# A change to a kernel

A Trainium2 kernel in Tile. Each change is traced through the code before it is run; then its result is given, and at the end why.

## The inputs

From the reference program:

~~~python
D_MODEL = 1024
BATCH = 1
SEQ = 2048
DEPTH = 1
DEC_BATCH = 8
DEC_SEQ = 4
PAST_LEN = 8192
PAGE_SIZE = 128
D_SSM = 512
SSM_GROUP = 16
N_GROUPS = D_SSM // SSM_GROUP
STATE_DIM = 64
N_HEADS = 8
N_KV = 2
HEAD_DIM = 64
Q_GROUP = N_HEADS // N_KV
D_ATTN = N_HEADS * HEAD_DIM
KV_DIM = N_KV * HEAD_DIM
WINDOW = 128
BLOCK = WINDOW
D_FF = 2816
CONV_W = 3
LN_EPS = 1e-5
ALPHA = (2 * DEPTH) ** 0.25
BETA = (8 * DEPTH) ** -0.25
D_IN = D_SSM + D_ATTN + 2 * KV_DIM + 2 * D_MODEL
SPLITS = [D_SSM, D_SSM + D_ATTN, D_SSM + D_ATTN + KV_DIM, D_SSM + D_ATTN + 2 * KV_DIM, D_SSM + D_ATTN + 2 * KV_DIM + D_MODEL]
kernel_name = 'hybrid_s5_swa_sink_convglu_deepnorm_step'
~~~

The reference program's inputs, by name, type and shape:

~~~text
x_prompt: float32 [1, 2048, 1024]
x_sample: float32 [8, 4, 1024]
cache_k_win: float32 [1, 8, 128, 2, 64]
cache_v_win: float32 [1, 8, 128, 2, 64]
state_ssm_re: float32 [1, 8, 32, 64]
state_ssm_im: float32 [1, 8, 32, 64]
state_ffn_conv: float32 [1, 8, 2, 2816]
w_in: float32 [1, 1024, 3328]
ssm_lam_re: float32 [1, 32, 64]
ssm_lam_im: float32 [1, 32, 64]
ssm_log_dt: float32 [1, 32]
ssm_b_re: float32 [1, 32, 64, 16]
ssm_b_im: float32 [1, 32, 64, 16]
ssm_c_re: float32 [1, 32, 16, 64]
ssm_c_im: float32 [1, 32, 16, 64]
ssm_d: float32 [1, 512]
w_glu: float32 [1, 512, 2048]
attn_sinks: float32 [1, 8]
w_attn_br: float32 [1, 512, 1024]
w_o: float32 [1, 1024, 1024]
ln1_g: float32 [1, 1024]
ln1_b: float32 [1, 1024]
w_up: float32 [1, 1024, 5632]
conv_w: float32 [1, 3, 2816]
conv_b: float32 [1, 2816]
w_down: float32 [1, 2816, 1024]
ln2_g: float32 [1, 1024]
ln2_b: float32 [1, 1024]
~~~

## The kernel

This version passes the check below. Parts that the changes do not touch are left out, as marked.

~~~python
import math
from contextlib import ExitStack
import concourse.bass as bass
import concourse.tile as tile
from concourse import mybir
from concourse._compat import with_exitstack
F32 = mybir.dt.float32
F32R = mybir.dt.float32r
I32 = mybir.dt.int32
AF = mybir.ActivationFunctionType
OP = mybir.AluOpType
PSUM = bass.MemoryType.PSUM
DRAM = bass.MemoryType.DRAM
DM, SEQ, TB = 1024, 2048, 512
NBLK = SEQ // TB
SPB = 1
DFF, NF = 2816, 22
NS = 32
WIN = 128
NEG = -1.0e30
ALPHA = 2.0 ** 0.25
SLOTS = 61
FU = 2
GROUPS = ((0, 12), (12, 22))
# ... lines 25 to 35 stand in the diff
GELU_A = 0.044715
GELU_S = math.sqrt(2.0 / math.pi)
def fills(fn):
    fn.fills = True
    return fn
class Background:
    def __init__(self):
        self.now = 0
        self.todo = []
        self.n = 0
    def add(self, at, fn, order=0):
        self.todo.append((self.now + at, -order, self.n, getattr(fn, "fills", False), fn))
        self.n += 1
    def chain(self, at, stages, gap=1):
        for i, fn in enumerate(stages):
            for f in fn if isinstance(fn, tuple) else (fn,):
                if f is not None:
                    self.add(at + i * gap, f, i)
    def tick(self):
        due = sorted((x for x in self.todo if x[0] <= self.now), key=lambda x: (x[3], x[0], x[1], x[2]))
        self.todo = [x for x in self.todo if x[0] > self.now]
        self.now += 1
        for x in due:
            x[4]()
    def drain(self):
        while self.todo:
            self.tick()
@with_exitstack
def tile_hybrid_layer(ctx: ExitStack, tc: tile.TileContext,
                      x_prompt, x_sample, cache_k, cache_v, st_re, st_im, st_conv,
                      w_in, lam_re, lam_im, log_dt, b_re, b_im, c_re, c_im, d_skip,
                      w_glu, sinks, w_br, w_o, ln1_g, ln1_b, w_up, conv_w, conv_b, w_down, ln2_g, ln2_b,
                      y_p, y_s, kwin_p, vwin_p, kwin_s, vwin_s, re_p, im_p, re_s, im_s, conv_p, conv_s):
    nc = tc.nc
    V, A, G, T, SP = nc.vector, nc.scalar, nc.gpsimd, nc.tensor, nc.sync
    const = ctx.enter_context(tc.tile_pool(name="const", bufs=1))
    pool = ctx.enter_context(tc.tile_pool(name="act", bufs=1))
    wp = ctx.enter_context(tc.tile_pool(name="wts", bufs=1))
    small = ctx.enter_context(tc.tile_pool(name="small", bufs=1))
    psum = ctx.enter_context(tc.tile_pool(name="psum", bufs=1, space=PSUM))
    dram = ctx.enter_context(tc.tile_pool(name="dram", bufs=1, space=DRAM))
    ctx.enter_context(tc.manual_schedule())
    cnt = [0]
    def uid(s):
        cnt[0] += 1
        return f"{s}_{cnt[0]}"
    def S(name, cols=512, dt=F32):
        return pool.tile([128, cols], dt, name=uid(name), tag="s", bufs=SLOTS)
    def P(name="ps", shape=(128, 512)):
        return psum.tile(list(shape), F32, name=uid(name), tag="p", bufs=8)
    def sm(name, cols, bufs=8):
        return small.tile([128, cols], F32, name=uid(name), tag=f"sm{cols}", bufs=bufs)
    def act(out, in_, func=AF.Identity, scale=1.0, bias=0.0, **kw):
        if func is AF.Identity and not isinstance(bias, bass.AP) and bias == 0.0 and not isinstance(scale, bass.AP):
            A.activation(out, in_, AF.Copy, scale=scale, **kw)
        else:
            A.activation(out, in_, func, scale=scale, bias=bias, **kw)
    def stt(out, a, s, b, op0, op1, eng=V, **kw):
        eng.scalar_tensor_tensor(out, a, s, b, op0=op0, op1=op1, **kw)
    def tt(out, a, b, op, eng=V):
        eng.tensor_tensor(out, a, b, op=op)
    def ts(out, a, s1, s2=None, op0=OP.mult, op1=None, eng=V):
        if op1 is None:
            eng.tensor_scalar(out, a, s1, None, op0=op0)
        else:
            eng.tensor_scalar(out, a, s1, s2, op0=op0, op1=op1)
    def u_cols(w, r0, kk, c0, m):
        return lambda t: [(t.rearrange("p (k m) -> p k m", k=kk),
                           w[r0:r0 + 128 * kk, c0:c0 + m].rearrange("(k p) m -> p k m", p=128))]
    def unit_src(key):
        k = key[0]
        if k == "u":
            return u_cols(w_in, key[1] * 256, 2, 0, 512)
        if k == "k":
            return u_cols(w_in, 0, 8, 1024, 128)
        if k == "v":
            return u_cols(w_in, 0, 8, 1152, 128)
        if k == "q":
            return lambda t: [(t.rearrange("p (k h m) -> p k h m", k=8, h=2)[:, :, h, :],
                               w_in[:, 512 + h * 256 + key[1] * 64:512 + h * 256 + key[1] * 64 + 64]
                               .rearrange("(k p) m -> p k m", p=128)) for h in range(2)]
        if k == "gs":
            return u_cols(w_in, 0, 8, 1280 + key[1] * 128, 128)
        if k == "ga":
            return u_cols(w_in, 0, 8, 2304 + key[1] * 128, 128)
        if k == "glu":
            return lambda t: [(t.rearrange("p (k h m) -> p k h m", k=4, h=2)[:, :, h, :],
                               w_glu[:, h * DM + key[1] * 128:h * DM + key[1] * 128 + 128]
                               .rearrange("(k p) m -> p k m", p=128)) for h in range(2)]
        if k == "br":
            return lambda t: [(t[64 * h:64 * h + 64].rearrange("p (k m) -> p k m", k=4),
                               w_br[256 * h:256 * h + 256, key[1] * 256:key[1] * 256 + 256]
                               .rearrange("(k p) m -> p k m", p=64)) for h in range(2)]
        if k == "wo":
            return u_cols(w_o, key[2] * 256, 2, key[1] * 512, 512)
        if k == "ua":
            return u_cols(w_up, 0, 8, key[1] * 128, 128)
        if k == "ug":
            return u_cols(w_up, 0, 8, DFF + key[1] * 128, 128)
        if k == "dn":
            return u_cols(w_down, (GROUPS[key[1]][0] + 2 * key[3]) * 128, 2, key[2] * 512, 512)
        raise KeyError(key)
    order = []
    for b in range(NBLK):
        order += [("u", i) for i in range(4)] + [("k",), ("v",)]
# ... lines 141 to 149 stand in the diff
                order += [("ua", f), ("ug", f)]
            order += [("dn", g, h, i) for h in range(2) for i in range((f1 - f0) // 2)]
    class Weights:
        def __init__(self):
            self.raw, self.ready = {}, {}
            self.pos = self.dmas = self.splits = 0
        def load_to(self, n):
            while self.dmas < min(n, len(order)):
                t = wp.tile([128, 1024], F32, name=uid("wr"), tag="wr", bufs=3)
                for d, s in unit_src(order[self.dmas])(t):
                    SP.dma_start(d, s)
                self.raw[self.dmas] = t
                self.dmas += 1
        def split_to(self, n, eng=None):
            while self.splits < min(n, len(order)):
                t = self.raw.pop(self.splits)
                hi = wp.tile([128, 1024], F32R, name=uid("wh"), tag="wh", bufs=4)
                lo = wp.tile([128, 1024], F32R, name=uid("wl"), tag="wl", bufs=4)
                act(hi, t)
                e = eng or (G if self.splits % 3 == 2 and self.splits > 24 else V)
                tt(lo, t, hi.bitcast(F32), OP.subtract, eng=e)
                self.ready[self.splits] = (hi, lo)
                self.splits += 1
        def ahead(self):
            self.load_to(self.pos + 4)
            self.split_to(self.pos + 3)
        def order_key(self):
            return order[self.pos - 1] if self.pos else None
        def get(self, key, held=0):
            assert order[self.pos] == key, (order[self.pos], key)
            i = self.pos
            self.pos += 1
            self.load_to(i + 4)
            self.split_to(i + min(3, 4 - held))
            return self.ready.pop(i)
    W = Weights()
    bg = Background()
    def ws_unit(hi, lo, kk, xh, xl, cols, psl=None, late=False, part=(0, None)):
        psl = psl or [P() for _ in cols]
        ops = [(k, w, x) for k in range(kk) for w, x in ((hi, xh), (hi, xl), (lo, xh))]
        if late:
            ops = ([(k, hi, xh) for k in range(kk)] + [(k, lo, xh) for k in range(kk)]
                   + [(k, hi, xl) for k in range(kk)])
        for i, (k, w, x) in list(enumerate(ops))[part[0]:part[1]]:
            for ps, (c0, n) in zip(psl, cols):
                T.matmul(ps[:, :n], w[:, k, :], x[k][:, c0:c0 + n], start=(i == 0), stop=(i == len(ops) - 1))
        return psl
    def tok_mm(ps, ah, al, wh, wl, first, last, m):
        T.matmul(ps[:m], ah, wh, start=first, stop=False)
        T.matmul(ps[:m], ah, wl, start=False, stop=False)
        T.matmul(ps[:m], al, wh, start=False, stop=last)
    def sample_mm(ps, a, wh, wl, first, last):
        if last:
# ... lines 203 to 206 left out
    def wide(n):
        t = [S("sp", 512, F32R) for _ in range((n + 7) // 8)]
# ... lines 209 to 247 left out
        ps = P()
# ... lines 249 to 256 left out
    for ct in range(4):
        for n in TABS:
            tabs[n, ct] = dram.tile([128, 512], F32, name=f"tab_{n}_{ct}")
# ... lines 260 to 266 left out
    def ssm_tables():
# ... lines 268 to 275 left out
        for r, src in enumerate((b_re, b_im)):
            SP.dma_start(bl4[:, r], src.rearrange("(a g) p c -> (g p) a c", g=2))
        cl = S("cl")
        for r, src in enumerate((c_re, c_im)):
# ... lines 280 to 432 left out
        def tile_steps(ct):
            A0, A1 = 4 * ct, 4 * ct + 4
# ... lines 435 to 438 left out
            def repeated(m, r, n):
                v = m[r][:, ct * 128:(ct + 1) * 128].rearrange("p (a c) -> p a c", c=16)
# ... lines 441 to 448 left out
            def into():
# ... lines 450 to 452 left out
                D.br = [S("brep"), S("brep")]
                for r in range(2):
                    act(xwv[r][:, :, 3, :], repeated(bm, r, 1)[:, :, 0, :])
                    act(D.br[r].rearrange("p (a s c) -> p a s c", s=4, c=16), repeated(bm, r, 4))
                cmul1(xwv[0][:, :, 0:3, :], xwv[1][:, :, 0:3, :], bm, pw3, 3,
                      D.s[:, 0:384].rearrange("p (a s c) -> p a s c", s=3, c=16))
            def out():
# ... lines 460 to 462 left out
                for r, nm in enumerate(("cr", "ci")):
                    made[nm, ct] = D.cw[r]
                    bg.add(2, lambda d=tabs[nm, ct], t=D.cw[r]: SP.dma_start(d, t))
            @fills
            def products():
                for r, nm in enumerate(("xr", "xi")):
# ... lines 469 to 473 left out
                    made[nm, ct] = o
                    bg.add(2, lambda d=tabs[nm, ct], t=o: SP.dma_start(d, t))
                D.ps = P()
                psv = D.ps.rearrange("p (a g t c) -> p a g t c", a=4, g=2, t=4)
                c0 = [c_[:, ct * 128:(ct + 1) * 128] for c_ in (cm[0], cneg)]
                for a in range(4):
                    for r in range(2):
                        T.matmul(psv[:, a, :, 0, :], D.br[r][:, a * 128:(a + 1) * 128], c0[r][:, a * 32:(a + 1) * 32],
                                 start=(r == 0), stop=(r == 1))
                    for r in range(2):
                        T.matmul(psv[:, a, :, 1:4, :], D.br[r][:, a * 128:(a + 1) * 128],
                                 D.cw[r].rearrange("p (a g t c) -> p a g t c", a=4, g=2, t=4)[:, a, :, 0:3, :],
                                 start=(r == 0), stop=(r == 1))
            def same():
# ... lines 488 to 497 left out
                made["tp", ct] = tp
                bg.add(2, lambda: SP.dma_start(tabs["tp", ct], tp))
                D.__dict__.clear()
            def phases():
# ... lines 502 to 514 left out
                made["er", ct], made["ei", ct] = er, ei
                bg.add(3, lambda: SP.dma_start(tabs["er", ct], er))
                bg.add(3, lambda: SP.dma_start(tabs["ei", ct], ei))
            return [into, out, products, same], phases
        steps = [(1, c_transposed)]
        gen = parameters()
        for i in range(5):
            steps.append((2 + i, lambda: next(gen, None)))
        steps.append((6, first_phases))
        for ct in range(4):
            fs, ph = tile_steps(ct)
            steps += [(CT0[ct] + i, f) for i, f in zip(TS, fs)]
            steps.append((CT0[ct] + TP, ph))
        return steps
# ... lines 529 to 531 left out
    def x_load(B, halves=(0, 1)):
# ... lines 533 to 538 left out
        if B.sp:
# ... lines 540 to 554 left out
        ps = P()
        for i in range(n):
            T.matmul(ps[:, 0:128], ident, mask[:, 0, :], start=True, stop=True)
    def x_split(B, k):
        if B.sp and k == 0:
            B.xs = wide(8)
        ps = P()
# ... lines 562 to 564 left out
        hi, lo = S("xh", 544, F32R), S("xl", 544, F32R)
        act(hi[:, 0:512], ps)
        tt(lo[:, 0:512], ps, hi[:, 0:512].bitcast(F32), OP.subtract)
        if B.sp:
            p2 = P()
            transpose_to(p2[:, 0:32], B.xin[4, h][0:32, c * 128:(c + 1) * 128], 32)
            act(hi[:, 512:544], p2[:, 0:32])
            act(B.xs[k][:, 0:32], p2[:, 0:32])
            tt(lo[:, 512:544], p2[:, 0:32], hi[:, 512:544].bitcast(F32), OP.subtract)
            tt(B.xs[k][:, 32:64], p2[:, 0:32], hi[:, 512:544].bitcast(F32), OP.subtract)
        B.xh[k], B.xl[k] = hi, lo
    def split(B, src, scale=None, name="z", own=None):
        n = 512 if own is not None else B.n
        hi, lo = S(name + "h", 544, F32R), S(name + "l", 544, F32R)
        if scale is None:
            act(hi[:, 0:n], src[:, 0:n])
            tt(lo[:, 0:n], src[:, 0:n], hi[:, 0:n].bitcast(F32), OP.subtract)
        else:
            act(hi[:, 0:n], src[:, 0:n], scale=scale)
            stt(lo[:, 0:n], src[:, 0:n], scale, hi[:, 0:n].bitcast(F32), OP.mult, OP.subtract)
# ... lines 585 to 588 left out
        return hi, lo
    def ssm_chain(B, ct):
        C = Blk()
        C.t = {}
        def load(names):
            for n in names:
                if B.b == 0:
                    C.t[n] = made.pop((n, ct))
                else:
                    C.t[n] = S("tb" + n)
                    SP.dma_start(C.t[n], tabs[n, ct])
        def load_in():
            load(("xr", "xi", "er", "ei"))
        def load_out():
            load(("cr", "ci", "tp"))
        @fills
        def s0():
            ps = P()
            for a in range(4):
                g = 8 * ct + 2 * a
                transpose_to(ps[:, a * 128:(a + 1) * 128], uT[:, g:g + 2].rearrange("p g s c -> p (g s c)"), 128)
            C.u = S("uP", 544)
            C.w = 136 if B.sp else 128
            C.uv = C.u[:, 0:4 * C.w].rearrange("p (a k) -> p a k", a=4)
            act(C.uv[:, :, 0:128], ps.rearrange("p (a k) -> p a k", a=4))
            if B.sp:
                ps = P()
                for a in range(4):
                    transpose_to(ps[:, a * 8:(a + 1) * 8], B.usT[ct][0:8, a * 128:(a + 1) * 128], 8)
                act(C.uv[:, :, 128:136], ps[:, 0:32].rearrange("p (a k) -> p a k", a=4))
        na = 1 if B.sp else 2
        @fills
        def s1():
            C.x = []
            for h in range(4 // na):
                ps = P()
                xv = ps[:, 0:2 * na * C.w].rearrange("p (a r k) -> p a r k", a=na, r=2)
                for a in range(na):
                    for r, n in enumerate(("xr", "xi")):
# ... lines 628 to 633 left out
        def s2():
            C.m = []
            if B.sp:
                C.xs = sm("xs", 64, 4)
                xs = C.xs.rearrange("p (r a k) -> p a r k", r=2, a=4)
            for h in range(2):
# ... lines 640 to 642 left out
                for i in range(0, 2, na):
# ... lines 644 to 646 left out
                    if B.sp:
# ... lines 648 to 651 left out
        def s3():
            for h in range(2):
                t1, t2, v1, v2 = C.m[h]
                for a in range(2):
                    gp = 4 * ct + 2 * h + a
# ... lines 657 to 659 left out
        def s4():
            C.h = []
            for h in range(2):
# ... lines 663 to 665 left out
                gp = 4 * ct + 2 * h
# ... lines 667 to 675 left out
        def s5():
# ... lines 677 to 683 left out
                T.matmul(o, hv[:, a % 2, 1, 0:128], C.t["ci"][:, sl], start=False, stop=True)
            C.y = ps
            if B.sp:
                ps = P()
                ops = ((lambda a: C.uv[:, a, 128:136], "tp"), (lambda a: B.h0[:, 0, 4 * ct + a, :], "cr"),
                       (lambda a: B.h0[:, 1, 4 * ct + a, :], "ci"))
                for i, (lhs, n) in enumerate(ops):
                    for a in range(4):
                        T.matmul(ps[32 * a:32 * a + 8, 0:128], lhs(a), C.t[n][:, a * 128:(a + 1) * 128],
                                 start=(i == 0), stop=(i == 2))
                C.ysp = ps
        def s6():
            C.yk = S("yk")
            act(C.yk.rearrange("p (t g c) -> p g t c", t=4, c=16), C.y.rearrange("p (g t c) -> p g t c", t=4, c=16))
            if B.sp:
                C.yks = S("yks")
                for a in range(4):
                    act(C.yks[0:8].rearrange("p (t a g c) -> p a g t c", t=4, a=4, g=2)[:, a],
                        C.ysp[32 * a:32 * a + 8, 0:128].rearrange("p (g t c) -> p g t c", t=4, c=16))
                sl = slice(4 * ct, 4 * ct + 4)
                h0, hn = B.h0, B.hn
                f = lambda r: a4[:, r, sl][:, :, None].to_broadcast([128, 4, 8])
                t1 = sm("hs", 32, 2)[:, :].rearrange("p (a b) -> p a b", a=4)
                for r in range(2):
                    xs = C.xs[:, r * 32:(r + 1) * 32].rearrange("p (a b) -> p a b", a=4)
                    tt(t1, h0[:, r, sl, :], f(0), OP.mult)
                    tt(hn[:, r, sl, :], t1, xs, OP.add)
                    tt(t1, h0[:, 1 - r, sl, :], f(1), OP.mult)
                    tt(hn[:, r, sl, :], hn[:, r, sl, :], t1, OP.add if r else OP.subtract)
        @fills
        def s7():
            ps = P()
            for t in range(4):
                transpose_to(ps[:, t * 128:(t + 1) * 128], C.yk[:, t * 128:(t + 1) * 128], 128)
            C.yt = ps
            if B.sp:
                ps = P()
                for t in range(4):
                    transpose_to(ps[:, t * 8:(t + 1) * 8], C.yks[0:8, t * 128:(t + 1) * 128], 8)
                C.yts = ps
        def s8():
            n = B.n
            y = S("y", 544)
            act(y[:, 0:512].rearrange("p (k t) -> p t k", t=4), C.yt.rearrange("p (t k) -> p t k", t=4))
            if B.sp:
                act(y[:, 512:544], C.yts[:, 0:32])
            q = S("yq", 544)
            act(q[:, 0:n], y[:, 0:n], AF.Square)
            stt(q[:, 0:n], q[:, 0:n], 1.0 / GELU_A, y[:, 0:n], OP.add, OP.mult)
            C.yy, C.q = y, q
        def s9():
            n, y, q = B.n, C.yy, C.q
            act(q[:, 0:n], q[:, 0:n], AF.Tanh, scale=GELU_S * GELU_A)
# ... lines 737 to 743 stand in the diff
        mk = mask[:, 2:4] if first else mask[:, 0:2]
        mk = mk.rearrange("p a k -> p (a k)")
        @fills
        def a0():
            C.s = [P(), P()]
            for j in range(4):
                o = C.s[j // 2][:, (j % 2) * 256:(j % 2) * 256 + 256]
                q = B.q[j][kv][:, qb * 128:(qb + 1) * 128]
                ks = slice(qb * 128, qb * 128 + 256)
                T.matmul(o, q, kh[kv][:, ks], start=True, stop=False)
                T.matmul(o, q, kl[kv][:, ks], start=False, stop=True)
        def a1():
            C.p = [S("pp"), S("pp")]
            C.nm = sm("nm", 4)
            for j in range(4):
                h = 4 * kv + j
                V.tensor_tensor_reduce(out=C.p[j // 2][:, (j % 2) * 256:(j % 2) * 256 + 256],
                                       in0=C.s[j // 2][:, (j % 2) * 256:(j % 2) * 256 + 256], in1=mk,
                                       scale=-0.125, scalar=nsk[:, h:h + 1], op0=OP.add, op1=OP.min,
                                       accum_out=C.nm[:, j:j + 1])
            C.es = sm("es", 4)
            tt(C.es, C.nm, sk[:, 4 * kv:4 * kv + 4], OP.add)
        def a2():
            C.sum = sm("su", 4)
            for j in range(4):
                o = C.p[j // 2][:, (j % 2) * 256:(j % 2) * 256 + 256]
                act(o, o, AF.Exp, scale=-1.0, bias=C.nm[:, j:j + 1], accum_out=C.sum[:, j:j + 1])
            act(C.es, C.es, AF.Exp)
            tt(C.sum, C.sum, C.es, OP.add)
            V.reciprocal(C.sum, C.sum)
        def a3():
            for j in range(4):
                o = C.p[j // 2][:, (j % 2) * 256:(j % 2) * 256 + 256]
                ts(o, o, C.sum[:, j:j + 1], eng=G)
        @fills
        def a4_():
            C.t = [P(), P()]
            for kt in range(2):
                for j in range(4):
                    o = (j % 2) * 256 + kt * 128
                    transpose_to(C.t[kt][:, j * 128:(j + 1) * 128], C.p[j // 2][:, o:o + 128], 128)
            B.pt[qb, kv] = [S("pt"), S("pt")]
            for kt in range(2):
                act(B.pt[qb, kv][kt], C.t[kt])
            C.__dict__.clear()
        @fills
        def a6():
            if kv == 1:
                B.ops[qb] = P()
                for h in range(2):
                    r = slice(64 * h, 64 * h + 64)
                    pt = B.pt.pop((qb, h))
                    for kt in range(2):
# ... lines 797 to 809 left out
    def sample_consts(B):
        B.h0 = small.tile([128, 2, 16, 8], F32, name="h0", tag="h0", bufs=1)
        B.hn = small.tile([128, 2, 16, 8], F32, name="hn", tag="hn", bufs=1)
        hl_, sl = S("h0l"), S("sl")
        for r, src in enumerate((st_re, st_im)):
# ... lines 815 to 819 left out
        for i, (r0, n) in enumerate(parts):
# ... lines 821 to 831 left out
        B.ms = small.tile([128, 192], F32, name="msm", tag="msm", bufs=1)
# ... lines 833 to 837 left out
        B.srow = small.tile([128, 2, 2], F32, name="srow", tag="srow", bufs=1)
        B.qs = small.tile([128, 8, 4, 4], F32, name="qs", tag="qs", bufs=1)
        B.kvs = small.tile([128, 2, 32], F32, name="kvs", tag="kvs", bufs=1)
# ... lines 841 to 844 left out
        ps = P()
# ... lines 846 to 853 left out
        ps = P()
        for i, (r0, n) in enumerate(parts):
            transpose_to(ps[:, r0:r0 + n], cl[0:n, i * 128:(i + 1) * 128], n)
        act(csi.rearrange("p b j f -> p (b j f)"), ps[:, 0:352])
    def sample_chain(B):
# ... lines 859 to 872 left out
        def c1():
# ... lines 874 to 887 left out
            for i, dst in enumerate((kwin_s, vwin_s)):
# ... lines 889 to 892 left out
        def c2():
            st = [P(), P()]
            for b in range(8):
                for kv in range(2):
                    r = slice(64 * kv, 64 * kv + 64)
                    T.matmul(st[kv][:, b * 16:b * 16 + 16], C.kt[b // 4][r, (b % 4) * 128:(b % 4) * 128 + 128],
                             B.qs[r, b].rearrange("p j t -> p (j t)"), start=True, stop=True)
            for kv in range(2):
                r = slice(64 * kv, 64 * kv + 64)
                T.matmul(st[kv][0:32, 128:256], B.kvs[r, 0, :], B.qs[r].rearrange("p b j t -> p (b j t)"),
                         start=True, stop=True)
            C.a, C.b = S("sa"), S("sb")
            for kv in range(2):
                act(C.a[:, kv * 128:(kv + 1) * 128], st[kv][:, 0:128])
                act(C.b[0:32, kv * 128:(kv + 1) * 128], st[kv][0:32, 128:256])
        @fills
        def c4():
# ... lines 910 to 913 left out
            C.p = S("sp")
# ... lines 915 to 940 left out
        def c8():
# ... lines 942 to 957 left out
            for j in range(4):
                if j not in B.oh:
                    B.oh[j], B.ol[j] = S("oh", 544, F32R), S("ol", 544, F32R)
                hi = B.oh[j][:, 512:544].rearrange("p (t b) -> p t b", t=4)
                lo = B.ol[j][:, 512:544].rearrange("p (t b) -> p t b", t=4)
                act(hi, ov[:, j])
                tt(lo, ov[:, j], hi.bitcast(F32), OP.subtract)
            B.ready += 1
            C.__dict__.clear()
        return [c0, None, c1, c2, c4, c6, c8]
    def sample_state_out(B):
        for r, dst in enumerate((re_s, im_s)):
# ... lines 970 to 975 left out
    def ln_part(B, i, h):
        m = rows(B, i)
        if h == 0:
            B.st[i] = small.tile([128, 2, 6], F32, name=uid("st"), tag="st", bufs=6)
        V.bn_stats(B.st[i][:m, h, :], B.z[i][h][:m, 0:512])
    def ln_stats(B, i):
        m = rows(B, i)
        st = B.st.pop(i)
        mv = sm("mv", 2)
        rs = sm("rs", 2)
        V.bn_aggr(mv[:m], st[:m])
# ... lines 987 to 1024 left out
    def ln2_last(B, i):
        st, mv, rs, z = B.st.pop(i), sm("mv", 2), sm("rs", 2), B.z.pop(i)
        V.bn_aggr(mv, st)
# ... lines 1028 to 1034 left out
    def new_block(b):
        B = Blk()
        B.b, B.t0, B.sp, B.last = b, b * TB, b == SPB, b == NBLK - 1
        B.n = 544 if B.sp else 512
        B.ready = 0
        B.cols = [(0, 256), (256, 288)] if B.sp else [(0, 512)]
        B.nt = 5 if B.sp else 4
        B.xh, B.xl, B.gyh, B.gyl, B.oh, B.ol, B.ops, B.pt = {}, {}, {}, {}, {}, {}, {}, {}
        B.q, B.st, B.xin, B.xk = {}, {}, {}, {}
        return B
    def body(B, nxt):
        n, cols = B.n, B.cols
        segs = [(i, c0, min(c, 512 - c0)) for i, (c0, c) in enumerate(cols)]
        ups = [P() for _ in range(B.nt)]
        for i in range(4):
            hi, lo = (w.rearrange("p (k m) -> p k m", k=2) for w in W.get(("u", i), 0 if B.b else max(0, 3 - i)))
            for kk in range(2):
# ... lines 1052 to 1055 left out
                for s in range(4):
                    tok_mm(ups[s], B.xh[k][:, s:512:4], B.xl[k][:, s:512:4], hi[:, kk], lo[:, kk],
                           k == 0, k == 7, 128)
                if B.sp:
                    sample_mm(ups[4], B.xs[k], hi[:, kk], lo[:, kk], k == 0, k == 7)
            if i == 3:
                for s in range(4):
                    (act if s % 2 else V.tensor_copy)(uT[:, :, s, :], ups[s].rearrange("p (g c) -> p g c", c=16))
                if B.sp:
# ... lines 1065 to 1068 left out
                    B.usT = [S("usT") for ct in range(4)]
                    def spread():
                        for ct in range(4):
                            for s in range(4):
                                SP.dma_start(B.usT[ct][0:8].rearrange("p (g s c) -> p g s c", s=4, c=16)[:, :, s, :],
                                            us[8 * s:8 * s + 8, ct * 128:(ct + 1) * 128]
# ... lines 1075 to 1078 left out
        def full(key, kk=8):
            hi, lo = (w.rearrange("p (k m) -> p k m", k=kk) for w in W.get(key))
            ps = ws_unit(hi, lo, kk, B.xh, B.xl, cols)
# ... lines 1082 to 1086 left out
            V.tensor_copy(vt[:, 0, :], vt[:, 4, :])
        ps = full(("k",))
        for i, c0, c in segs:
            sl = slice(128 + c0, 128 + c0 + c)
            for h in range(2):
                for r in range(2):
                    act(kh[h][64 * r:64 * r + 64, sl], ps[i][64 * h:64 * h + 64, 0:c])
            for h in range(2):
                r = slice(64 * h, 64 * h + 64)
                for o in (r, slice(64 - 64 * h, 128 - 64 * h)):
                    tt(kl[h][o, sl], ps[i][r, 0:c], kh[h][r, sl].bitcast(F32), OP.subtract)
        if B.last:
            kx = S("kx")
            act(kx[:, 0:128], ps[0][:, 384:512])
        if B.sp:
            act(B.kvs[:, 0, :], ps[1][:, 256:288])
        bg.tick()
        ps = full(("v",))
        vr = S("vr", 544)
        for i, c0, c in segs:
            act(vr[:, c0:c0 + c], ps[i][:, 0:c])
        if B.sp:
            act(B.kvs[:, 1, :], ps[1][:, 256:288])
        @fills
        def value_rows():
            ps = P()
            for i in range(4):
                transpose_to(ps[:, i * 128:(i + 1) * 128], vr[:, i * 128:(i + 1) * 128], 128)
            act(vt[:, 1:5, :].rearrange("p a d -> p (a d)"), ps)
        bg.add(1, value_rows)
        bg.tick()
        def query(j):
            ps = full(("q", j))
            B.q[j] = [S("q", 512, F32R) for _ in range(2)]
            for i, c0, c in segs:
                for h in range(2):
                    r, o = (slice(64 * x, 64 * x + 64) for x in (h, 1 - h))
                    act(B.q[j][h][r, c0:c0 + c], ps[i][r, 0:c])
                for h in range(2):
                    r, o = (slice(64 * x, 64 * x + 64) for x in (h, 1 - h))
                    tt(B.q[j][h][o, c0:c0 + c], ps[i][r, 0:c], B.q[j][h][r, c0:c0 + c].bitcast(F32), OP.subtract)
            if B.sp:
                act(B.qs[:, :, j, :], ps[1][:, 256:288].rearrange("p (t b) -> p b t", t=4))
            bg.tick()
        if B.b:
            for j in range(4):
                query(j)
        if B.last:
            t = S("kwo")
            ps = P()
            transpose_to(ps[:, 0:128], kx[:, 0:128], 128)
            act(t[:, 0:128], ps[:, 0:128])
            G.dma_start(kwin_p.rearrange("w h d -> w (h d)"), t[:, 0:128])
            G.dma_start(vwin_p.rearrange("w h d -> w (h d)"), vt[:, 4, :])
        def attention(at):
# ... lines 1142 to 1148 stand in the diff
        for j in range(8):
            if B.b == 0 and j == QP:
                for i in range(4):
                    query(i)
                attention(TA)
            ps = full(("gs", j))
            t = S("gs", 544)
            for p_, (c0, c) in zip(ps, cols):
                act(t[:, c0:c0 + c], p_[:, 0:c], AF.Tanh, scale=0.5)
            gs.append(t)
            bg.tick()
        ta = {}
        def gate_a(j):
            ps = full(("ga", j))
            t = S("ta", 544)
            for p_, (c0, c) in zip(ps, cols):
# ... lines 1165 to 1181 stand in the diff
                act(t[:, c0:c0 + c], b_[:, 0:c], AF.Tanh, scale=0.5)
                stt(t[:, c0:c0 + c], t[:, c0:c0 + c], 1.0, a_[:, 0:c], OP.add, OP.mult)
            stt(gs[j][:, 0:n], gs[j][:, 0:n], 1.0, t[:, 0:n], OP.add, OP.mult)
            bg.tick()
        B.gyh.clear()
        B.gyl.clear()
        if B.sp:
            sample_state_out(B)
        B.z = {}
# ... lines 1191 to 1199 stand in the diff
                j = 2 * jj + h
                ps = ws_unit(hi[:, :, h], lo[:, :, h], 4, B.oh, B.ol, cols)
                if h:
                    W.ahead()
                t = ta.pop(j)
                for p_, (c0, c) in zip(ps, cols):
                    stt(t[:, c0:c0 + c], t[:, c0:c0 + c], 1.0, p_[:, 0:c], OP.add, OP.mult)
                stt(t[:, 0:n], gs[j][:, 0:n], 0.5, t[:, 0:n], OP.mult, OP.add)
                mh[j], ml[j] = split(B, t, 0.5, "mg", ms[j])
                gs[j] = None
            bg.tick()
            if jj == 2:
                for i in range(B.nt):
                    z = [S("xr"), S("xr")]
                    for h in range(2):
                        sl = slice(h * 512, (h + 1) * 512)
                        if i < 4:
                            SP.dma_start(z[h], x_prompt[B.t0 + i * 128:B.t0 + (i + 1) * 128, sl])
                        else:
# ... lines 1219 to 1226 stand in the diff
        bg.drain()
        def wo_mm(ps, i, hi, lo, k0):
            m = rows(B, i)
            c0 = i * 128
            for kk in range(2):
                k = k0 + kk
                if i == 4:
                    sample_mm(ps, ms[k], hi[:, kk], lo[:, kk], k == 0, k == 7)
                else:
                    tok_mm(ps, mh[k][:, c0:c0 + m], ml[k][:, c0:c0 + m], hi[:, kk], lo[:, kk], k == 0, k == 7, m)
        def lower_rows(z, ps, m):
            if m == 32:
                tt(z[:32, 0:512], z[:32, 0:512], ps[32:64], OP.add)
        def wo_evict(ps, i, h):
            m = rows(B, i)
            z = B.z[i][h]
            stt(z[:m, 0:512], z[:m, 0:512], ALPHA, ps[:m], OP.mult, OP.add)
            lower_rows(z, ps, m)
            ln_part(B, i, h)
        g1t, b1t = bcast(ln1_g, "g1t"), bcast(ln1_b, "b1t")
        acc = [P() for _ in range(B.nt)]
        for i in range(4):
            hi, lo = (w.rearrange("p (k m) -> p k m", k=2) for w in W.get(("wo", 0, i)))
            for t in range(B.nt):
                wo_mm(acc[t], t, hi, lo, 2 * i)
            bg.tick()
        W.load_to(W.pos + 4)
        W.split_to(W.pos + 3)
        for t in range(B.nt):
            if t == 4:
                W.split_to(W.pos + 4)
            wo_evict(acc[t], t, 0)
        acc = {}
        four = [[w.rearrange("p (k m) -> p k m", k=2) for w in W.get(("wo", 1, i), i)] for i in range(4)]
        x1h = {k: S("x1h", 544, F32R) for k in range(8)}
        x1l = {k: S("x1l", 544, F32R) for k in range(8)}
        tps = {}
        scales = {}
        def ln_scale(i):
            scales[i] = ln_stats(B, i)
        def ln1(i):
            m = rows(B, i)
            rs = scales.pop(i)
            z = B.z[i]
            act(z[1][:m, 0:512], z[1][:m, 0:512], AF.Identity, scale=rs[:m, 0:1], bias=rs[:m, 1:2])
            ts(z[0][:m, 0:512], z[0][:m, 0:512], rs[:m, 0:1], rs[:m, 1:2], op0=OP.mult, op1=OP.add)
        def x1_transpose(i):
            m = rows(B, i)
            for k in range(8):
                src = B.z[i][k // 4][:m, (k % 4) * 128:(k % 4) * 128 + 128]
                if i == 4:
                    if k == 0:
                        tps[4] = P()
# ... lines 1280 to 1291 left out
        def x1_evict(half):
# ... lines 1293 to 1298 left out
            f = [S("x1f") for _ in range(4)]
# ... lines 1300 to 1324 left out
        for t in ([0, 4, 1] if B.sp else [0, 1]):
# ... lines 1326 to 1331 left out
        if B.sp:
# ... lines 1333 to 1350 left out
        if B.sp:
            for fn in x1_evict(2):
                fn()
# ... lines 1354 to 1358 left out
        def ffn_tail(f, pa, meanwhile):
            ae = S("ae", 544)
            G.tensor_copy(ae[:, 0:2], cc[:, :, f])
            for i, c0, c in segs:
                act(ae[:, 2 + c0:2 + c0 + c], pa[i][:, 0:c])
# ... lines 1364 to 1369 left out
            if B.sp:
# ... lines 1371 to 1373 left out
                act(ex[:, 16:48], pa[1][:, 256:288])
# ... lines 1375 to 1386 left out
        def ffn_gate(f, pg, meanwhile):
            c_ = fst.c
            for p_, (c0, c) in zip(pg, cols):
# ... lines 1390 to 1393 left out
        def first_units():
            units = [(n_, f) for f in range(2) for n_ in ("ua", "ug")]
            w = [[x.rearrange("p (k m) -> p k m", k=8) for x in W.get(key, i)] for i, key in enumerate(units)]
            if B.sp:
                halves = cols
# ... lines 1399 to 1405 left out
            def half0(i, late=False, part=(0, None)):
                if not B.sp and v0[i] is None:
                    pv_[i] = [P()]
                    v0[i], v1[i] = pv_[i][0][:, 0:256], pv_[i][0][:, 256:512]
                ws_unit(*w[i], 8, x1h, x1l, halves[0:1], v0[i:i + 1], late=late, part=part)
            def half1(i, late=False):
                if B.sp:
                    v1[i] = P()
                    pv_[i] = [v0[i], v1[i]]
                ws_unit(*w[i], 8, x1h, x1l, halves[1:2], v1[i:i + 1], late=late)
# ... lines 1416 to 1422 left out
            for i in (2, 3):
                if i == FU:
                    x1_transpose(2)
                    x1_transpose(3)
                    for fn in x1_evict(1):
                        fn()
# ... lines 1429 to 1436 left out
        for g, (f0, f1) in enumerate(GROUPS):
            if B.sp:
                hs.update(zip(range(f0, f1), wide(f1 - f0)))
            if g == 1 and nxt is not None and nxt.sp:
                steps = sample_consts(nxt)
                for at in (1, 6, 9):
                    bg.add(at, lambda: next(steps, None))
            if g == 0:
                first_units()
            for f in range(f0 or 2, f1):
                wa = [w.rearrange("p (k m) -> p k m", k=8) for w in W.get(("ua", f))]
                pa = ws_unit(*wa, 8, x1h, x1l, cols)
                ffn_tail(f, pa, W.ahead)
                bg.tick()
                wg = [w.rearrange("p (k m) -> p k m", k=8) for w in W.get(("ug", f))]
                pg = ws_unit(*wg, 8, x1h, x1l, cols)
                hh[f], hl[f] = ffn_gate(f, pg, W.ahead)
                bg.tick()
            if g == 1:
                x1h.clear()
                x1l.clear()
# ... lines 1458 to 1499 left out
                if outer:
                    four = [get(nu - 4 + i, i) for i in range(4)]
                    for t in range(B.nt):
                        for i in range(4):
                            dn_mm(t, nu - 4 + i, four[i])
                        dn_evict(t)
                        ln2_last(B, t)
                    del four
            hh.clear()
            hl.clear()
            hs.clear()
        if nxt is not None:
            nxt.tb = bg.now
        if not B.last:
            for t in range(B.nt):
                n0, n1, n2 = ln2_chain(B, t)
                bg.add(0, n0)
                bg.add(t, n1)
                bg.add(t + 1, n2)
    def last_states():
        ps = P()
        for r in range(2):
            transpose_to(ps[0:16, r * 128:(r + 1) * 128], hc[:, r, :], 128)
        t = S("hco")
        act(t[0:16, 0:256], ps[0:16, 0:256])
        for r, dst in enumerate((re_p, im_p)):
            G.dma_start(dst.rearrange("(a g) p -> a (g p)", g=2), t[0:16, r * 128:(r + 1) * 128])
        ps = P()
        transpose_to(ps[0:44, 0:128], cc.rearrange("p j f -> p (j f)"), 128)
        t = S("cco")
        act(t[0:44, 0:128], ps[0:44, 0:128])
        G.dma_start(conv_p.rearrange("j (f p) -> (j f) p", p=128), t[0:44, 0:128])
        co = conv_s.rearrange("b j (f p) -> (b j f) p", p=128)
        cs2 = cso.rearrange("p b j f -> p (b j f)")
        for r0, m in ((0, 128), (128, 128), (256, 96)):
            ps = P()
            transpose_to(ps[0:m, 0:128], cs2[:, r0:r0 + m], 128)
            t = S("cso")
            act(t[0:m, 0:128], ps[0:m, 0:128])
            G.dma_start(co[r0:r0 + m], t[0:m, 0:128])
    B = new_block(0)
    x_quarter(B, 0)
    W.load_to(1)
    x_quarter(B, 1)
    W.load_to(2)
    x_load(B, (1,))
    W.load_to(3)
    vector_loads()
    x_split(B, 0)
    x_split(B, 1)
    warm_up(10)
    for at, step in ssm_tables():
        bg.add(at, step)
# ... lines 1553 to 1564 stand in the diff
    bg.drain()
_INS = ['x_prompt', 'x_sample', 'cache_k_win', 'cache_v_win', 'state_ssm_re', 'state_ssm_im', 'state_ffn_conv',
        'w_in', 'ssm_lam_re', 'ssm_lam_im', 'ssm_log_dt', 'ssm_b_re', 'ssm_b_im', 'ssm_c_re', 'ssm_c_im', 'ssm_d',
        'w_glu', 'attn_sinks', 'w_attn_br', 'w_o', 'ln1_g', 'ln1_b', 'w_up', 'conv_w', 'conv_b', 'w_down',
        'ln2_g', 'ln2_b']
_OUTS = [(1, 2048, 1024), (8, 4, 1024), (1, 1, 128, 2, 64), (1, 1, 128, 2, 64), (1, 8, 128, 2, 64),
         (1, 8, 128, 2, 64), (1, 1, 32, 64), (1, 1, 32, 64), (1, 8, 32, 64), (1, 8, 32, 64),
         (1, 1, 2, 2816), (1, 8, 2, 2816)]
def build(nc):
    aps = {}
    shapes = {'x_prompt': (1, 2048, 1024), 'x_sample': (8, 4, 1024), 'cache_k_win': (1, 8, 128, 2, 64),
              'cache_v_win': (1, 8, 128, 2, 64), 'state_ssm_re': (1, 8, 32, 64), 'state_ssm_im': (1, 8, 32, 64),
              'state_ffn_conv': (1, 8, 2, 2816), 'w_in': (1, 1024, 3328), 'ssm_lam_re': (1, 32, 64),
              'ssm_lam_im': (1, 32, 64), 'ssm_log_dt': (1, 32), 'ssm_b_re': (1, 32, 64, 16),
              'ssm_b_im': (1, 32, 64, 16), 'ssm_c_re': (1, 32, 16, 64), 'ssm_c_im': (1, 32, 16, 64),
              'ssm_d': (1, 512), 'w_glu': (1, 512, 2048), 'attn_sinks': (1, 8), 'w_attn_br': (1, 512, 1024),
              'w_o': (1, 1024, 1024), 'ln1_g': (1, 1024), 'ln1_b': (1, 1024), 'w_up': (1, 1024, 5632),
              'conv_w': (1, 3, 2816), 'conv_b': (1, 2816), 'w_down': (1, 2816, 1024), 'ln2_g': (1, 1024),
              'ln2_b': (1, 1024)}
    args = []
    for name in _INS:
        ap = nc.dram_tensor(f"in_{name}", shapes[name], F32, kind="ExternalInput").ap()
        args.append(ap if name == 'x_sample' else ap[0])
    for i, shape in enumerate(_OUTS):
        ap = nc.dram_tensor(f"out_{i}", shape, F32, kind="ExternalOutput").ap()
        for _ in range({0: 1, 1: 0, 2: 2, 3: 2, 6: 2, 7: 2, 10: 2}.get(i, 1)):
            ap = ap[0]
        args.append(ap)
    with tile.TileContext(nc) as tc:
        tile_hybrid_layer(tc, *args)
def kernel(**inputs):
    import numpy as np
    import concourse.bacc as bacc
    from concourse.bass_utils import run_bass_kernel_spmd
    nc = bacc.Bacc("TRN2", target_bir_lowering=False, num_devices=1)
    build(nc)
    arrays = {f"in_{name}": np.ascontiguousarray(inputs[name]) for name in _INS}
    r = run_bass_kernel_spmd(nc, [arrays], core_ids=[0])
    return tuple(r.results[0][f"out_{i}"] for i in range(len(_OUTS)))
~~~

## The check

Each version is built for the chip and then run in the instruction-level simulator with its race detector on. The run must end, and the outputs must be finite and agree with the reference within bounds. A version can fail by a data race, a semaphore race, a deadlock, NaN or inf, wrong values, a read of memory that it has not written, or a refusal by the build. The simulator fills memory that was never written with NaN and refuses most reads of bytes that still belong to an earlier tile. Tile gives a tile its slot at its first write; tiles of one tag take their slots in the order in which the code first writes them, while other ready work may be reordered; a deadlock over slots is found when the kernel is built. The race detector takes semaphore waits and drains, with what follows from them, as order. Queue order serves between TensorE's matmuls and transposes, except in the row-tile case below; on another engine it does not order a compute instruction's write after an earlier compute instruction's read, whatever the distance. It also counts as data races, when nothing orders them, two engines on one PSUM bank and 32-partition quadrant, reads included; two matmuls from different row tiles of one tiling mode into one bank and quadrant; and two Pool instructions in which different Q7 cores both read or both write the same 16 partitions, the cores being counted from each operand's start partition. A wait on an engine's compute instruction covers its earlier compute instructions. Most reads of SBUF or PSUM bytes last written under another tensor's name are refused, padding included.

## Change 1, to the kernel above

~~~diff
--- before.py
+++ after.py
@@ -25,11 +25,9 @@
 CT0 = (7, 9, 10, 11)
 TS, TP, TC = (0, 1, 3, 4), 3, 4
 TA = 1
-ST = (2, 3, 5, 6)
-ST1 = (2, 3, 5, 6)
+ST = (2, 5, 7, 10)
 AT = 1
-AT1 = 1
-AS = 7
+AS = 9
 AS0 = 5
 SC = 9
 QP = 8
@@ -141,9 +139,7 @@
         gq = [("gs", j) for j in range(8)]
         at = 0 if b else QP
         order += gq[:at] + [("q", j) for j in range(4)] + gq[at:]
-        order += [("ga", j) for j in range(8) if b == 0] + [("glu", j) for j in range(8)]
-        for jj in range(4):
-            order += [("ga", j) for j in (2 * jj, 2 * jj + 1) if b] + [("br", jj)]
+        order += [("ga", j) for j in range(8)] + [("glu", j) for j in range(8)] + [("br", jj) for jj in range(4)]
         order += [("wo", h, i) for h in range(2) for i in range(4)]
         for g, (f0, f1) in enumerate(GROUPS):
             for f in range(f0, f1):
@@ -737,7 +733,9 @@
             stt(y[:, 0:n], q[:, 0:n], 1.0, y[:, 0:n], OP.add, OP.mult)
             B.gyh[ct], B.gyl[ct] = split(B, y, 0.5, "gy")
             C.__dict__.clear()
-        return [load_in, None, s0, s1, s2, (load_out, s3), s4, s5, s6, s7, s8, s9]
+        if B.b == 0:
+            return [load_in, load_out], [s0, s1, s2, s3, s4, None, s5, s6, s7, s8, s9]
+        return [], [load_in, None, s0, None, s1, s2, (load_out, s3), s4, None, s5, s6, s7, s8, s9]
     def attn_chain(B, qb, kv):
         C = Blk()
         first = B.b == 0 and qb == 0
@@ -1142,7 +1140,7 @@
             for i in range(8):
                 bg.chain(at + ((AS if B.b else AS0) * i) // 5, attn_chain(B, i // 2, i % 2))
         if B.b:
-            attention(AT1 if B.sp else AT)
+            attention(AT)
         if B.sp:
             bg.chain(SC, sample_chain(B))
         gs = []
@@ -1165,17 +1163,20 @@
                 act(t[:, c0:c0 + c], p_[:, 0:c], AF.Tanh, scale=0.5)
             ta[j] = t
             bg.tick()
-        if B.b == 0:
-            if QP == 8:
-                for i in range(4):
-                    query(i)
-                attention(TA)
-            for j in range(8):
-                gate_a(j)
+        if B.b == 0 and QP == 8:
+            for i in range(4):
+                query(i)
+            attention(TA)
+        for j in range(8):
+            gate_a(j)
+        B.xh.clear()
+        B.xl.clear()
         for j in range(8):
             hi, lo = (w.rearrange("p (k h m) -> p k h m", k=4, h=2) for w in W.get(("glu", j)))
-            pa = ws_unit(hi[:, :, 0], lo[:, :, 0], 4, B.gyh, B.gyl, cols)
-            pb = ws_unit(hi[:, :, 1], lo[:, :, 1], 4, B.gyh, B.gyl, cols)
+            pa, pb = ([P() for _ in cols] for _ in range(2))
+            for part in ((0, 9), (9, 12)) if j == 0 else ((0, 12),):
+                for h, ps in enumerate((pa, pb)):
+                    ws_unit(hi[:, :, h], lo[:, :, h], 4, B.gyh, B.gyl, cols, ps, part=part)
             W.ahead()
             t = S("tb", 544)
             for a_, b_, (c0, c) in zip(pa, pb, cols):
@@ -1191,9 +1192,6 @@
         mh, ml = {}, {}
         ms = wide(8) if B.sp else [None] * 8
         for jj in range(4):
-            for j in (2 * jj, 2 * jj + 1):
-                if j not in ta:
-                    gate_a(j)
             assert B.ready == B.nt
             hi, lo = (w.rearrange("p (k h m) -> p k h m", k=4, h=2) for w in W.get(("br", jj)))
             for h in range(2):
@@ -1219,8 +1217,6 @@
                             for t in range(4):
                                 SP.dma_start(z[h][8 * t:8 * t + 8], x_sample[:, t, sl])
                     B.z[i] = z
-        B.xh.clear()
-        B.xl.clear()
         B.oh.clear()
         B.ol.clear()
         B.q.clear()
@@ -1553,12 +1549,11 @@
     for b in range(NBLK):
         nxt = new_block(b + 1) if b + 1 < NBLK else None
         for ct in range(4):
-            st = ssm_chain(B, ct)
-            if b:
-                bg.chain((ST1 if B.sp else ST)[ct], st)
-            else:
-                bg.add(CT0[ct] + TC, st[0])
-                bg.chain(CT0[ct] + TC, st[2:])
+            tables, steps = ssm_chain(B, ct)
+            at = ST[ct] if b else CT0[ct] + TC
+            for fn in tables:
+                bg.add(at, fn)
+            bg.chain(at, steps)
         body(B, nxt)
         if nxt is not None:
             B = nxt
~~~

### Trace

1. Hunks in order.
- Constants: `ST` becomes (2, 5, 7, 10), `AS` 9; `ST1` and `AT1` go.
- `order`: all eight `ga` units precede `glu`, and four `br` follow, in every block.
- `ssm_chain` returns tables and steps. Block 0 pops both table sets at once; later blocks get a 14-entry chain.
- `attention(AT)`: same start value, 1.
- `gate_a` runs eight times before `glu`; the `B.xh`/`B.xl` clears move before `glu`; `glu` 0 is issued in parts (0,9) and (9,12) (tag `p`).
- The `gate_a` calls inside `br`, and the late clears, go.
- The main loop adds the table functions and then the chain.

2. Weight order. The body consumes u, k, v, (q), gs, (q in block 0), ga, glu, br, wo. For b≥1, `at = 0` puts the queries before gs, and for b=0 `QP` = 8 puts them after. The ga loop then meets `("ga", 0..7)`, so the assertion in `get` holds.

3. Deleted names. `ST1` was used only in the old loop and `AT1` only in the old attention call, both replaced in the printed lines. Closed.

4. Block 0 tables. `load_out` now runs at `CT0[ct] + 4` and pops `("tp", ct)`. `same` writes it at `CT0[ct] + TS[3]` = +4, the same tick. Neither carries `fills` and both have order 0. `same` was added before the block loop, so its `n` is smaller and it runs first. `phases` at +3 fills er and ei. The `cr`/`ci` entries come from `out` at +1 and `xr`/`xi` from `products` at +3. Closed.

5. Are all gy pairs present at glu 0? The old last `s9` for b≥1 sat at 6+11 = 17, the 18th tick, and k, v, four q and eight gs give 14. The passing code therefore shows at least 4 ticks in the u loop, whose tick lines are left out; 4 is one per unit. The new `s9` of ct 3 is at 10+13 = 23, tick 24, against 4+2+4+8+8 = 26. In block 0 it is at 15+10 = 25, tick 26, again against 26. That holds if block 0 also ticks four times in u.

6. glu parts. `ops` has 12 entries, three per k; part (0,9) covers k = 0..2 and (9,12) covers k = 3. `start` is at i = 0 and `stop` at i = 11. pa and pb occupy separate banks, so neither start clears the other's bits. No gap.

7. Early clear of `xh`. Printed readers are the u loop and `full`; the last is ga 7, now before the clear. Fine.

8. Assertion `B.ready == B.nt`. The old last attention start was 1+49//5 = 10 with 18 ticks left before `br`, so the last stage index is at most 7. The new start is 1+63//5 = 13, at most 20, with 24 ticks left. Holds.

9. PSUM tag `p`, eight banks, in block 1 (`B.sp`, so na = 1). `s1` makes 4//1 = 4 tiles, read in `s2` one tick later. `s5` makes 2 (`C.y`, `C.ysp`), read in `s6`. `s7` makes 2, read in `s8`. `a0` makes 2, read in `a1`. Each `full` needs 2, since `cols` has two entries. Question: do the banks held across a `full` stay at six or fewer?

10. Old schedule. s1 at 5, 6, 8, 9; s5 at 9, 10, 12, 13; s7 at 11, 12, 14, 15; attention was added when now = 10, so a0 falls at 11, 12, 13, 15 and on. At 9: 4+2 held, plus 2 for `full`, makes 8. At 12: s5 2, s7 2, a0 2, `full` 2, makes 8. It fitted exactly.

11. New schedule. Chain indices: s0 2, s1 4, s2 5, s4 7, s5 9, s6 10, s7 11, s9 13. With bases 2, 5, 7, 10, s1 is at 6, 9, 11, 14 and s5 at 11, 14, 16, 19. With `(9*i)//5` = 0, 1, 3, 5, 7, 9, 10, 12, a0 is at 11, 12, 14, 16, 18, 20, 21, 23. At 11: s1 of ct 2 holds 4, s5 of ct 0 holds 2, and a0 of i = 0 holds 2, all eight banks. The next `full(("gs", 1))` then needs two more. Position 14 repeats it with ct 3, ct 1 and i = 2.

12. Could a reader run ahead and free a bank? After that `full`, `t = S("gs", 544)` is first written from its banks. The readers come in the next tick: `a1` writes `C.p = S("pp")`, and `s6` writes `C.yk = S("yk")` and `yks`. `s2` has its body left out; it fills the `C.m` that `s3` unpacks as t1, t2, v1, v2, presumably tag `s` tiles. Tiles of tag `s` are first written in code order, so pp and yk cannot precede gs. gs waits for the `full` matmuls, those wait for a bank, and a bank waits for a1, s6 or s2. The circle closes, if the attention chain begins with `a0` (its return line is left out) and u ticks exactly four times.

13. SBUF tag `s`, 61 slots, block 1 at position 19: xh/xl 16, gs 8, ta 2, q up to 8, gy 4, ct 2 y and q 2, ct 3 about 6, oh/ol 8, attention about 6, sample loads a few. That is near or above 61. The old code at this point had no ta tiles and no live ct 3 chain. Hidden stages prevent an exact total, but the pressure points the same way.

14. Data hazards. The moved calls add no hand-written semaphore, and `uT` is still rewritten only after all chains of the block. The changed stages have the same writers and readers, so no race or uninitialised read appears.

15. Ranking. The strongest finding is the bank cycle in block 1, where ten banks are asked of eight; slot pressure in tag `s` is second. Both would be met when the kernel is built, before any value exists. The reservations are the unseen attention return line, the u ticks and the body of `s2`. The forecast is a deadlock over slots.

Verdict before the run: it deadlocks (chance of passing: 37 in 100).

### Result

The version deadlocked.

~~~text
DeadlockException: Deadlock detected!
Tile ps_1165_7181 (needed by I-7183, InstMatmult from kernel.py::191) is waiting for a slot of tag 'p' of pool 'psum' (bufs=8); all of that tag's slots are held by ps_1157_7133, ps_1158_7146, ps_1159_7159, ps_1160_7162, ps_1161_7165, ps_1162_7168, ps_1163_7171, ps_1164_7172.
If the tiles on a line above must be live at the same time, raise bufs= for their tag or give some of them another tag.
  line 1595, in kernel: build(nc)
  line 1588, in build: with tile.TileContext(nc) as tc:
~~~

## Trying a fix

Step 11 found this: ps_1157 and ps_1158 are `s5`, ps_1159 to ps_1162 `s1`, ps_1163 and ps_1164 `a0`; ps_1165 opens the next `full`. Block 1 needs `ST` bases that keep them apart. Step 13's pressure on tag `s` is eased by moving `SC` behind the `ga` units.

~~~diff
--- before.py
+++ after.py
@@ -27,8 +27,9 @@
 TA = 1
 ST = (2, 5, 7, 10)
+ST1 = (2, 3, 5, 6)
 AT = 1
 AS = 9
 AS0 = 5
-SC = 9
+SC = 16
 QP = 8
 GELU_A = 0.044715
@@ -1551,5 +1552,5 @@
         for ct in range(4):
             tables, steps = ssm_chain(B, ct)
-            at = ST[ct] if b else CT0[ct] + TC
+            at = (ST1 if B.sp else ST)[ct] if b else CT0[ct] + TC
             for fn in tables:
                 bg.add(at, fn)
~~~

In block 1 `s1` falls at 6, 7, 9, 10, before attention begins; `s5` at 11, 12, 14, 15 and `s7` at 13, 14, 16, 17. Position 14 holds six banks, which leaves two for `full`. The sample chain ends 22 ticks after its start, within the 24 before `br`. Tag `s` is the main risk: `xh`, `gs`, `ta`, `q`, `gy` and `oh` come near 61, and left-out stages hide the exact total. Chance of passing: 66 in 100.

The patched version passed the check.

The pass confirms that the new bases, together with the later `SC`, keep block 1 within eight banks and 61 slots; the patched version was not run on a chip. It cures the fault and gives up the wider bases in that block only. "ends 22 ticks after its start" is false: the sample chain ends 22 ticks after `bg.chain` adds it, six after its start. The `SC` hunk guesses at left-out stages and is unproven alone.

## Why change 1 failed

The rule is in the message: tag `p` has `bufs=8`, and a ninth tile waits while all eight are held. The readers `s6`, `s2` and `a1` come a tick later, behind the next `full`. Before the change the bases of `ST1` with the shorter chain ended every `s1` by position 9, before `a0` began at 11, so four-bank `s1` tiles never met attention's.

On a chip. The build stops while the instructions are being ordered, so no program exists and nothing reaches a chip.

The trace in hindsight. The forecast of a deadlock was right. Step 11 decided it: 2+4+2 banks held and two more wanted. One false detail there: "The next `full(("gs", 1))`". With its own four u ticks, gs 0 ticks at 10 and gs 1 at 11, so the next is gs 2. Step 12 rested on the left-out body of `s2` and the word "presumably"; step 5 derived at least four u ticks and took exactly four as a guess. Step 13's slot pressure was an estimate that the failing result does not test; the patched version passes with `SLOTS` still 61, but it also moves the chains and the sample chain, so it does not settle that estimate either.

To carry over. When a change to stage offsets or chain gaps moves work between ticks, tabulate for each tick the PSUM tiles carried to the next tick and add those the next foreground unit allocates, in each kind of block, first the one where `cols` has two entries. A sum above eight deadlocks when those tiles must be live at the same time and the readers of the carried tiles can only come after that unit.
